# A change to a kernel

A Trainium2 kernel in Tile. Each change is traced through the code before it is run; then its result is given, and at the end why.

## The inputs

From the reference program:

~~~python
D_MODEL = 2048
BATCH = 1
SEQ = 256
DEPTH = 1
CHUNK = 64
Q_BLOCK = 128
D_PLE = 256
EPS = 1e-6
POOL_WIDTH = D_MODEL // 2
POOL_WINDOWS = (2, 4, 8, 16)
POOL_GROUPS = len(POOL_WINDOWS)
POOL_GROUP_WIDTH = POOL_WIDTH // POOL_GROUPS
V_HEAD = 128
MLA_HEADS = (D_MODEL // 2) // V_HEAD
MLA_WIDTH = MLA_HEADS * V_HEAD
QK_NOPE = 128
QK_ROPE = 64
QK_HEAD = QK_NOPE + QK_ROPE
Q_LORA = 512
KV_LORA = 512
ROPE_THETA = 10000.0
MIX_WIDTH = POOL_WIDTH + MLA_WIDTH
IN_COLS = POOL_WIDTH + Q_LORA + KV_LORA + QK_ROPE
PEER_HEADS = 8
PEER_NKEYS = 128
PEER_EXPERTS = PEER_NKEYS * PEER_NKEYS
PEER_DKEY = 256
PEER_HALF = PEER_DKEY // 2
PEER_TOPK = 16
PEER_TOK_BLOCK = 128
N_ATT_HEADS = 8
HEAD_DIM = 128
ATT_WIDTH = N_ATT_HEADS * HEAD_DIM
MOBA_BLOCK = 256
MOBA_TOPK = 3
Q_CHUNK = 128
N_SGU_GROUPS = 8
SGU_GROUP_DIM = 128
SGU_WIDTH = N_SGU_GROUPS * SGU_GROUP_DIM
SGU_CHUNK = 128
IN_WIDTH = 4 * ATT_WIDTH + 3 * SGU_WIDTH + 2 * D_MODEL
NEG_INF = -1e30
def setup_inputs(seed=0):
    out = dict(first_inputs(seed))
    for name, value in second_inputs(seed + 1).items():
        if name != "x":
            out[name + "_2"] = value
    return out
def setup_inputs(seed=0):
    import zlib
    import numpy as np
    out = dict(_drawn_inputs(seed))
    spreads = {}
    factors = {'mix_norm_gain': 3.028,
     'q_lat_gain': 8.0,
     'kv_lat_gain': 6.671,
     'q_norm_gain': 8.0,
     'k_norm_gain': 7.377,
     'ple_norm_gain': 193.078,
     'norm_g_2': 8.0,
     'q_norm_g_2': 34.932,
     'k_norm_g_2': 90.876,
     'sgu_norm_g_2': 24.292,
     'b_spatial_2': 9.861,
     'ffn_norm_gain': 4.114}
    for name, (base, spread) in spreads.items():
        noise = np.random.default_rng([zlib.crc32(name.encode()), seed]).standard_normal(out[name].shape)
        drawn = base * np.exp(spread * noise) if base else spread * noise
        out[name] = __import__('jax').numpy.asarray(drawn.astype(out[name].dtype))
    for name, factor in factors.items():
        out[name] = (out[name] * factor).astype(out[name].dtype)
    return out
~~~

## The kernel

This version passes the check below. Parts that the changes do not touch are left out, as marked.

~~~python
import math
from contextlib import ExitStack
import numpy as np
import concourse.bass as bass
import concourse.tile as tile
from concourse import mybir
from concourse._compat import with_exitstack
from concourse.masks import make_identity
F32 = mybir.dt.float32
F32R = mybir.dt.float32r
BF16 = mybir.dt.bfloat16
I32 = mybir.dt.int32
U32 = mybir.dt.uint32
AF = mybir.ActivationFunctionType
OP = mybir.AluOpType
AX = mybir.AxisListType.X
EPS = 1e-6
GC1 = math.sqrt(2.0 / math.pi)
GC3 = GC1 * 0.044715
NEG = -3.0e38
FH = 64
class Background:
    def __init__(self):
        self.gens, self.credit = [], 0.0
    def add(self, g):
        self.gens.append(g)
    def one(self):
        if not self.gens:
            return 0.0
        try:
            c = next(self.gens[0])
            return 1.0 if c is None else c
        except StopIteration:
            self.gens.pop(0)
            return 0.0
    def run(self, budget):
        self.credit = min(self.credit, 0.0) + budget
        while self.credit > 0 and self.gens:
            self.credit -= self.one()
    def drain(self):
        while self.gens:
            self.one()
        self.credit = 0.0
class Stream:
    def __init__(self):
        self.steps, self.ip, self.im = [], 0, 0
    def prep(self):
        while self.ip < len(self.steps) and self.ip <= self.im + self.steps[self.ip].la:
            self.steps[self.ip].prep()
            self.ip += 1
    def adv(self, n, bg=None, budget=1.0):
        for _ in range(n):
            self.prep()
            self.steps[self.im].mm()
            self.im += 1
            if bg is not None:
                bg.run(budget)
def pipelined(stages, n, cost):
    for i in range(n + len(stages) - 1):
        for s in reversed(range(len(stages))):
            if 0 <= i - s < n:
                stages[s](i - s)
        yield cost
@with_exitstack
def tile_kernel(ctx: ExitStack, tc: tile.TileContext, A, out, dbg=None):
    nc = tc.nc
    V, S, T, G, SP = nc.vector, nc.scalar, nc.tensor, nc.gpsimd, nc.sync
    PS = bass.MemoryType.PSUM
    dbg = dbg or {}
    const = ctx.enter_context(tc.tile_pool(name="const", bufs=1))
    wp = ctx.enter_context(tc.tile_pool(name="wp", bufs=1))
    xp = ctx.enter_context(tc.tile_pool(name="xp", bufs=1))
    psp = ctx.enter_context(tc.tile_pool(name="psp", bufs=4, space=PS))
    ctx.enter_context(tc.manual_schedule())
    def raw_tile():
        return wp.tile([128, 2048], F32, tag="raw", name="raw", bufs=3)
    def wh_tile():
        return wp.tile([128, 512], F32R, tag="wh", name="wh", bufs=8)
    def wl_tile():
        return wp.tile([128, 512], F32R, tag="wl", name="wl", bufs=8)
    def bank(tag):
        return psp.tile([128, 512], F32, tag=tag, name=tag)
    def dump(name, ap):
        if name in dbg:
            SP.dma_start(dbg[name], ap)
    def split(hi, lo, src):
        S.activation(hi, src, AF.Copy)
        V.tensor_tensor(lo, src, hi.bitcast(F32), op=OP.subtract)
    def split_scaled(hi, lo, src, col):
        S.activation(hi, src, AF.Copy, scale=col)
        V.scalar_tensor_tensor(lo, src, col, hi.bitcast(F32), op0=OP.mult, op1=OP.subtract)
    def rsqrt(y, m, n):
        ti = const.tile([128, 16], I32, tag="rs_i", name="rs_i", bufs=2)
        b = const.tile([128, 16], F32, tag="rs_b", name="rs_b", bufs=2)
        ti, b = ti[:, :n], b[:, :n]
        V.tensor_scalar(ti, m.bitcast(I32), 1, None, op0=OP.logical_shift_right)
        V.tensor_scalar(y.bitcast(I32), ti, -1.0, 1597463007.0, op0=OP.mult, op1=OP.add)
        for _ in range(3):
            V.scalar_tensor_tensor(b, y, -0.5, m, op0=OP.mult, op1=OP.mult)
            V.tensor_tensor(b, b, y, op=OP.mult)
            V.scalar_tensor_tensor(y, b, 1.5, y, op0=OP.add, op1=OP.mult)
    def rms_r(y, ssq, n, inv):
        m = const.tile([128, 16], F32, tag="rs_m", name="rs_m", bufs=2)[:, :n]
        V.tensor_scalar(m, ssq, inv, EPS, op0=OP.mult, op1=OP.add)
        rsqrt(y, m, n)
    h = const.tile([128, 2, 2048], F32, name="h")
    ident = const.tile([128, 128], F32, name="ident")
    make_identity(nc, ident)
    gc = const.tile([128, 92], F32, name="gc")
    gst = const.tile([16, 128], F32, name="gst")
# ... lines 111 to 114 left out
    pt = bank("ms")
# ... lines 116 to 118 left out
    def gains_gen():
        g2t = const.tile([76, 128], F32, name="gst2")
# ... lines 121 to 137 left out
        for _ in range(6):
            yield 1.5
        pt = bank("ms")
        T.transpose(pt[:, :76], g2t, ident[:76, :76])
        S.activation(gc[:, 16:92], pt[:, :76], AF.Copy)
        yield 0.3
    def gcol(name, k=0):
        return gc[:, cols[name] + k:cols[name] + k + 1]
    def bcast(ap, n):
        return bass.AP(tensor=ap.tensor, offset=ap.offset, ap=[[0, 128], [1, n]])
    junk = const.tile([128, 512], BF16, name="junk")
    strm = Stream()
    bg = Background()
    class GStep:
        def __init__(self, g, k):
            self.g, self.k = g, k
            self.la = 2 if len(g.chunks) < 3 else 1
        def prep(self):
            g, k = self.g, self.k
            if k % g.kper == 0:
                n = min(g.kper, g.nk - k)
                raw = raw_tile()[:, :n * g.ncols].rearrange("p (k c) -> p k c", k=n)
                src = g.W[(g.k0 + k) * 128:(g.k0 + k + n) * 128, g.col0:g.col0 + g.ncols]
                SP.dma_start(raw, src.rearrange("(k p) c -> p k c", p=128))
                g.raw = raw
            raw = g.raw[:, k % g.kper, :]
            self.w = []
            for c0, sz in g.chunks:
                hi, lo = wh_tile()[:, :sz], wl_tile()[:, :sz]
                split(hi, lo, raw[:, c0:c0 + sz])
                self.w.append((hi, lo))
        def mm(self):
            g, k = self.g, self.k
            if k == 0:
                g.acc = [[bank(g.tags[c]) for c in range(len(g.chunks))] for tb in range(2)]
            first, last = k == 0, k == g.nk - 1
            for tb in range(2):
# ... lines 175 to 189 left out
    C1024 = [(0, 512), (512, 512)]
    def gemm(W, nk, col0, chunks, lhs, evac, k0=0, kper=2, tags=("acc", "acc", "ms"), after=None):
        g = Group()
        g.W, g.nk, g.col0, g.chunks, g.lhs, g.evac, g.k0, g.kper, g.tags, g.after = (
            W, nk, col0, chunks, lhs, evac, k0, kper, tags, after)
        g.ncols = sum(s for _, s in chunks)
        for k in range(nk):
            strm.steps.append(GStep(g, k))
    xt = {}
    def new_xt():
        xt["h"] = xp.tile([128, 16, 256], F32R, tag="xh", name="xh")
        xt["l"] = xp.tile([128, 16, 256], F32R, tag="xl", name="xl")
    def lhs_pair(hi, lo):
        return lambda k, tb: (hi()[:, k, tb * 128:(tb + 1) * 128], lo()[:, k, tb * 128:(tb + 1) * 128])
    lhs_x = lhs_pair(lambda: xt["h"], lambda: xt["l"])
    def transposed(src, col, hi, lo, j, n=2):
        pt = bank("ms")
        for kk in range(n):
            for tb in range(2):
                k = n * j + kk
                T.transpose(pt[:, kk * 256 + tb * 128:kk * 256 + (tb + 1) * 128],
                            src[:, tb, k * 128:(k + 1) * 128], ident)
        for kk in range(n):
            k = n * j + kk
            split_scaled(hi[:, k, :], lo[:, k, :], pt[:, kk * 256:(kk + 1) * 256], col(k))
    def xt_gen(gname, j0, j1):
        for j in range(j0, j1):
            transposed(h, lambda k: gcol(gname, k), xt["h"], xt["l"], j)
            yield
    def flat(t):
        return t.rearrange("p a b -> p (a b)")
    def small(name, n):
        return const.tile([128, n], F32, name=name)
    ssp = {n: const.tile([128, 2, 4], F32, name=f"ss_{n}") for n in ("mix", "ffn", "ple", "n2")}
    rr = {n: small(f"r_{n}", 2) for n in ("mix", "ffn", "ple", "n2")}
    def square_part(name, tb, c0):
        S.activation(junk, h[:, tb, c0:c0 + 512], AF.Square, accum_out=ssp[name][:, tb, c0 // 512:c0 // 512 + 1])
    def finish_r(name):
        ss = const.tile([128, 2], F32, tag="ss2", name="ss2", bufs=2)
        V.tensor_reduce(ss, ssp[name], AX, OP.add)
        rms_r(rr[name], ss, 2, 1.0 / 2048)
    p1 = ExitStack()
    mx = p1.enter_context(tc.tile_pool(name="mx", bufs=1))
    def m8(shape, dt=F32, name="m8"):
        return mx.tile(shape, dt, tag="m8", name=name, bufs=7)
    lat = m8([128, 2, 1024], name="lat")
    krope = mx.tile([128, 2, 64], F32, name="krope")
    xpool = m8([128, 2, 1024], name="xpool")
    band = m8([128, 4, 384], name="band")
    r_lat = mx.tile([128, 4], F32, name="r_lat")
    L = {}
    tabs = {n: mx.tile([128, 2, 64], F32, name=n) for n in ("qc", "qs", "kc", "ks")}
    def ev_lat(tb, c0, sz, ps):
        r = rr["mix"][:, tb:tb + 1]
        n = min(sz, 1024 - c0)
        S.activation(lat[:, tb, c0:c0 + n], ps[:, :n], AF.Copy, scale=r)
        if n < sz:
            S.activation(krope[:, tb], ps[:, n:sz], AF.Copy, scale=r)
    def ev_pool(tb, c0, sz, ps):
        S.activation(xpool[:, tb, c0:c0 + sz], ps, AF.Copy, scale=rr["mix"][:, tb:tb + 1])
    def ev_q(i):
        def f(tb, c0, sz, ps):
            S.activation(L["q"][tb].rearrange("p h d -> p (h d)")[:, 768 * i + c0:768 * i + c0 + sz], ps, AF.Copy,
                         scale=r_lat[:, tb:tb + 1])
        return f
    def ev_kv(base):
        def f(tb, c0, sz, ps):
            S.activation(L["kv"][:, tb].rearrange("p h d -> p (h d)")[:, base + c0:base + c0 + sz], ps, AF.Copy,
                         scale=r_lat[:, 2 + tb:3 + tb])
        return f
    def ev_h(base, ss=None):
        def f(tb, c0, sz, ps):
            d = h[:, tb, base + c0:base + c0 + sz]
            V.tensor_tensor(d, ps, d, op=OP.add)
            if ss:
                square_part(ss, tb, base + c0)
        return f
    gemm(A["w_in"][0], 16, 1024, [(0, 384), (384, 352), (736, 352)], lhs_x, ev_lat, kper=1)
    C512 = [(0, 512)]
    def ev_pool_at(base):
        return lambda tb, c0, sz, ps: ev_pool(tb, base + c0, sz, ps)
    gemm(A["w_in"][0], 16, 0, C512, lhs_x, ev_pool_at(0), kper=4)
# ... lines 272 to 289 left out
    def setup_gen():
        rg = mx.tile([128, 2, 64], F32, name="rg")
        G.dma_start(rg[:, 0], bcast(A["q_norm_gain"][0, 128:192], 64))
        G.dma_start(rg[:, 1], bcast(A["k_norm_gain"][0, 128:192], 64))
        posi = mx.tile([128, 2], I32, name="posi")
        G.dma_start(posi, A["positions"][0].rearrange("(b p) -> p b", p=128))
        inv = mx.tile([128, 32], F32, name="inv")
# ... lines 297 to 310 left out
        V.tensor_scalar(ge, dlt, 0.0, None, op0=OP.is_ge)
        V.tensor_scalar(eq, dlt, 0.0, None, op0=OP.is_equal)
# ... lines 313 to 319 left out
        posf = mx.tile([128, 2], F32, name="posf")
        V.tensor_copy(posf, posi)
        ang = mx.tile([128, 2, 32], F32, name="ang")
        for tb in range(2):
            V.tensor_scalar(ang[:, tb], inv, posf[:, tb:tb + 1], None, op0=OP.mult)
        yield 0.5
        MAGIC = 12582912.0
# ... lines 327 to 329 left out
        trig = mx.tile([128, 2, 2, 32], F32, name="trig")
        kk = mx.tile([128, 2, 32], F32, name="kk")
# ... lines 332 to 353 left out
    def mixstat_gen():
        for c in range(4):
            for tb in range(2):
                square_part("mix", tb, c * 512)
                yield 0.5
        finish_r("mix")
        yield 1.5
# ... lines 361 to 370 left out
    ssl = mx.tile([128, 6], F32, name="ssl")
# ... lines 372 to 381 left out
        for tb in range(2):
# ... lines 383 to 388 left out
    for _ in range(16):
# ... lines 390 to 396 left out
    L["kv"] = mx.tile([128, 2, 8, 256], F32, name="kv")
    def pool_gen():
        dT = xp.tile([128, 8, 256], F32, tag="xh", name="dT")
        wpool = L["wpool"]
        yp = xp.tile([128, 2, 8, 256], F32R, tag="xl", name="yp")
# ... lines 402 to 423 left out
    qkr = {n: mx.tile([128, 4, 256], F32, name=n) for n in ("qTr", "kTr")}
    rqk = {n: mx.tile([128, 2, 8], F32, name=n) for n in ("rq", "rk")}
    ssh = mx.tile([128, 2, 8], F32, name="ssh")
    sqp = mx.tile([128, 8, 64], F32, name="sqp")
    def sumsq(src, n):
        for tb in range(2):
            for hd in range(8):
                S.activation(junk[:, :n], src[tb][:, hd, 0:n], AF.Square, accum_out=ssh[:, tb, hd:hd + 1])
            yield 0.5
    def rotate(dst, x, ct, st, tmp):
        n = x.shape[1]
        cb = ct[:, None, :].to_broadcast([128, n, 64])
        sb = st[:, None, :].to_broadcast([128, n, 64])
        V.tensor_tensor(dst, x, cb, op=OP.mult)
        V.tensor_tensor(tmp, x, sb, op=OP.mult)
        V.tensor_tensor(dst[:, :, 0:32], dst[:, :, 0:32], tmp[:, :, 32:64], op=OP.subtract)
        V.tensor_tensor(dst[:, :, 32:64], dst[:, :, 32:64], tmp[:, :, 0:32], op=OP.add)
    def nope_T(dst, src, colname, hd):
        pt = bank("ms")
        for i in range(2):
            for tb in range(2):
                T.transpose(pt[:, i * 256 + tb * 128:i * 256 + (tb + 1) * 128], src[tb][:, hd + i, 0:128], ident)
        S.activation(dst[:, hd:hd + 2, :].rearrange("p a b -> p (a b)"), pt, AF.Copy, scale=gcol(colname))
    def rope_T(dst, rot, j):
        pt = bank("ms")
        for i in range(2):
            for tb in range(2):
                T.transpose(pt[:, i * 256 + tb * 128:i * 256 + (tb + 1) * 128],
                            rot[:, tb, 4 * j + 2 * i:4 * j + 2 * i + 2, :].rearrange("p a b -> p (a b)"), ident)
        V.tensor_copy(dst[:, 2 * j:2 * j + 2, :].rearrange("p a b -> p (a b)"), pt)
# ... lines 454 to 462 left out
        for tb in range(2):
# ... lines 464 to 472 left out
    krot = mx.tile([128, 2, 64], F32, name="krot")
# ... lines 474 to 482 left out
        for tb in range(2):
# ... lines 484 to 486 left out
        for tb in range(2):
# ... lines 488 to 490 left out
        for tb in range(2):
# ... lines 492 to 500 left out
    mask1 = mx.tile([128, 256], F32, name="mask1")
    G.memset(mask1, 0.0)
    G.memset(mask1[0:64, 192:256], -1e30)
    def softmax(pool, s, ps, rcol, mask, n):
        V.scalar_tensor_tensor(s[:, :n], ps, rcol, mask[:, 256 - n:256], op0=OP.mult, op1=OP.add)
        nm = pool.tile([128, 2], F32, tag="nm", name="nm", bufs=6)
        V.tensor_reduce(nm[:, 0:1], s[:, :n], AX, OP.max, negate=True)
        return nm
    def softmax2(s, nm, n):
        S.activation(s[:, :n], s[:, :n], AF.Exp, bias=nm[:, 0:1], accum_out=nm[:, 1:2])
        V.reciprocal(nm[:, 1:2], nm[:, 1:2])
        S.activation(s[:, :n], s[:, :n], AF.Copy, scale=nm[:, 1:2])
    def probs_T(pool, s0, s1):
        pt = bank("ms")
        T.transpose(pt[:, 0:128], s0[:, 0:128], ident)
        T.transpose(pt[:, 128:256], s1[:, 0:128], ident)
        T.transpose(pt[:, 256:384], s1[:, 128:256], ident)
        pT = pool.tile([128, 384], F32, tag="pT", name="pT", bufs=2)
        S.activation(pT, pt[:, 0:384], AF.Copy)
        return pT
    odone = [0]
    def att_gen():
        rq, kv = rqk["rq"], L["kv"]
        sv, nv, pv = {}, {}, {}
        def scores(hd):
            r, i = 64 * (hd % 2), hd // 2
            ps = bank("ms")
            for tb in range(2):
                n = 128 * (tb + 1)
                o = ps[:, tb * 256:tb * 256 + n]
                T.matmul(o, qkn["qTn"][:, hd, tb * 128:(tb + 1) * 128], qkn["kTn"][:, hd, 0:n], start=True, stop=False)
                T.matmul(o, qkr["qTr"][r:r + 64, i, tb * 128:(tb + 1) * 128], qkr["kTr"][r:r + 64, i, 0:n],
                         start=False, stop=True)
            sv[hd] = [mx.tile([128, 256], F32, tag=f"s{tb}", name=f"s{tb}", bufs=3) for tb in range(2)]
            nv[hd] = [softmax(mx, sv[hd][tb], ps[:, tb * 256:tb * 256 + 128 * (tb + 1)], rq[:, tb, hd:hd + 1], mask1,
                              128 * (tb + 1)) for tb in range(2)]
        def exps(hd):
            for tb in range(2):
                softmax2(sv[hd][tb], nv[hd][tb], 128 * (tb + 1))
        def probs(hd):
            pv[hd] = probs_T(mx, *sv[hd])
        def outs(hd):
            po = bank("ms")
            T.matmul(po[:, 0:256], kv[:, 0, hd, 128:256], pv[hd][:, 0:256], start=True, stop=False)
            T.matmul(po[:, 128:256], kv[:, 1, hd, 128:256], pv[hd][:, 256:384], start=False, stop=True)
            split(ot["h"][:, hd, :], ot["l"][:, hd, :], po[:, 0:256])
            odone[0] = hd + 1
# ... lines 548 to 583 left out
    tk = p2.enter_context(tc.tile_pool(name="tk", bufs=1))
    big = p2.enter_context(tc.tile_pool(name="big", bufs=1))
    PT = big.tile([128, FH, 256], F32, name="PT")
    pq2 = [PT[:, FH - 24 + 8 * i:FH - 16 + 8 * i, :].rearrange("p a b -> p (a b)").rearrange("p (b c) -> p b c", b=2)
           for i in range(2)]
    skT = PT[:, FH - 8:FH, :].rearrange("p a b -> p (a b)").rearrange("p (s n) -> p s n", s=16)
    def t1(dt, name):
        return tk.tile([128, 256], dt, tag="t1", name=name, bufs=5)
    def g2(shape, dt=F32, name="g2"):
        return tk.tile(shape, dt, tag="g2", name=name, bufs=5)
    iota = tk.tile([128, 16], F32, name="iota")
    G.iota(iota, pattern=[[1, 16]], base=0, channel_multiplier=0, allow_small_or_imprecise_dtypes=True)
    r_bc = tk.tile([128, 256], F32, name="r_bc")
    iota8 = tk.tile([128, 128, 8], BF16, name="iota8")
    G.iota(iota8, pattern=[[1, 128], [0, 8]], base=0, channel_multiplier=0, allow_small_or_imprecise_dtypes=True)
    eT = tk.tile([128, 2, 256], BF16, name="eT")
    gT = tk.tile([128, 3, 256], BF16, name="gT")
    vsel2 = [tk.tile([128, 8, 16], F32, name=f"vsel{s}") for s in range(2)]
    i122 = [[tk.tile([128, 8, 16], F32, name=f"i{s}{b}") for s in range(2)] for b in range(2)]
    csel2 = [tk.tile([128, 8, 16], U32, name=f"csel{s}") for s in range(2)]
    esel = [tk.tile([128, 128], F32, name=f"e{s}") for s in range(2)]
    gsel = tk.tile([128, 128], F32, name="gsel")
    PP = {}
    def ev_pq(i):
        def f(tb, c0, sz, ps):
            S.activation(pq2[i][:, tb, c0:c0 + sz], ps, AF.Copy, scale=rr["ffn"][:, tb:tb + 1])
        return f
    for i in range(2):
        gemm(A["w_pq"][0], 16, 1024 * i, C1024, lhs_x, ev_pq(i))
    state = {"fdone": 0, "tdone": 0}
    class UStep:
        def __init__(self, half, f):
            self.half, self.f = half, f
            self.la = 0 if half and not f else 1
        def prep(self):
            e = (self.half * FH + self.f) * 128
            raw = raw_tile()[:, 0:2048]
            SP.dma_start(raw, A["expert_u"][0, e:e + 128, :])
            self.u = []
            for q in range(4):
                pt = bank("ms")
                for i in range(4):
                    k = 4 * q + i
                    T.transpose(pt[:, i * 128:(i + 1) * 128], raw[:, k * 128:(k + 1) * 128], ident)
                hi, lo = wh_tile(), wl_tile()
                split(hi, lo, pt)
                self.u.append((hi, lo))
        def mm(self):
            acc = bank("acc")[:, 0:256]
            for k in range(16):
                hi, lo = self.u[k // 4]
# ... lines 635 to 640 left out
            S.activation(a, acc, AF.Square)
            S.activation(a, a, AF.Copy, scale=GC3, bias=GC1)
            V.tensor_tensor(a, a, acc, op=OP.mult)
            pend.append((self.f, acc, a))
    pend = []
    def u_finish():
        if not pend:
            return
        f, x, a = pend.pop()
        S.activation(a, a, AF.Tanh)
        td = state["tdone"]
        if td:
            V.scalar_tensor_tensor(a[:, :td], a[:, :td], 1.0, x[:, :td], op0=OP.add, op1=OP.mult)
            V.tensor_tensor(PT[:, f, :td], a[:, :td], PT[:, f, :td], op=OP.mult)
        if td < 256:
            V.scalar_tensor_tensor(PT[:, f, td:], a[:, td:], 1.0, x[:, td:], op0=OP.add, op1=OP.mult)
        state["fdone"] = f + 1
    class VStep:
        la = 1
        acc = None
        def __init__(self, half, f):
            self.half, self.f = half, f
        def prep(self):
            e = (self.half * FH + self.f) * 128
            raw = raw_tile()[:, 0:2048]
            SP.dma_start(raw, A["expert_v"][0, e:e + 128, :])
            ph = t1(F32R, "ph")
            pl = t1(F32R, "pl")
            split(ph, pl, PT[:, self.f, :])
            self.p = (ph, pl)
            self.w = []
            for c in range(4):
                hi, lo = wh_tile(), wl_tile()
                split(hi, lo, raw[:, c * 512:(c + 1) * 512])
                self.w.append((hi, lo))
        def mm(self):
            first, last = self.f == 0, self.f == FH - 1
            if first:
                VStep.acc = [[bank("acc" if tb == 0 else "ms") for c in range(4)] for tb in range(2)]
# ... lines 680 to 687 left out
            if last:
                for tb in range(2):
                    for c in range(4):
                        d = h[:, tb, c * 512:(c + 1) * 512]
                        V.tensor_tensor(d, VStep.acc[tb][c], d, op=OP.add)
                        if self.half == 1:
                            square_part("ple", tb, c * 512)
    for half in range(2):
        for f in range(FH):
            strm.steps.append(UStep(half, f))
        for f in range(FH):
            strm.steps.append(VStep(half, f))
    def sk_gen():
        sk = raw_tile().rearrange("p (a b) -> p a b", a=16)
        S.dma_start(sk[:, 0:8], A["sub_k1"][0].rearrange("h n d -> n h d"))
        S.dma_start(sk[:, 8:16], A["sub_k2"][0].rearrange("h n d -> n h d"))
        yield
        yield
        yield
        yield
        for j in range(4):
            pt = bank("ms")
            for i in range(4):
                T.transpose(pt[:, i * 128:(i + 1) * 128], sk[:, 4 * j + i, :], ident)
            V.tensor_copy(skT[:, 4 * j:4 * j + 4, :].rearrange("p a b -> p (a b)"), pt)
            yield
        pt = bank("ms")
        for tb in range(2):
            T.transpose(pt[:, tb * 128:(tb + 1) * 128], rr["ffn"][:, tb:tb + 1].to_broadcast([128, 128]), ident)
        V.tensor_copy(r_bc, pt[:, 0:256])
        yield
    def p_gen():
        pin = g2([128, 2, 256], name="pin")
        S.dma_start(pin, A["p"][0, 0].rearrange("(b p) c -> p b c", p=128))
        PP["h"] = g2([128, 2, 256], F32R, "pph")
        PP["l"] = g2([128, 2, 256], F32R, "ppl")
        yield
        yield
        yield
        pt = bank("ms")
        for kk in range(2):
            for tb in range(2):
                T.transpose(pt[:, kk * 256 + tb * 128:kk * 256 + (tb + 1) * 128],
                            pin[:, tb, kk * 128:(kk + 1) * 128], ident)
        split(flat(PP["h"]), flat(PP["l"]), pt)
        yield
    def scores_gen(grp):
        for h2 in range(2):
            qT = []
            for i in range(2):
                hd = 2 * h2 + i
                pt = bank("ms")
                for side in range(2):
                    for tb in range(2):
                        c0 = hd * 256 + side * 128
                        T.transpose(pt[:, side * 256 + tb * 128:side * 256 + (tb + 1) * 128],
                                    pq2[grp][:, tb, c0:c0 + 128], ident)
                t = g2([128, 2, 256], name="qT")
                S.activation(t.rearrange("p a b -> p (a b)"), pt, AF.Copy)
                qT.append(t)
                yield 0.5
            for tb in range(2):
                ps = bank("ms")
                for i in range(2):
                    for side in range(2):
                        T.matmul(ps[:, (2 * i + side) * 128:(2 * i + side + 1) * 128],
                                 qT[i][:, side, tb * 128:(tb + 1) * 128],
                                 skT[:, side * 8 + 4 * grp + 2 * h2 + i, :], start=True, stop=True)
                s = g2([128, 4, 128], name="sc")
                S.activation(s.rearrange("p a b -> p (a b)"), ps, AF.Copy)
                yield 0.5
                yield from topk_pair(tb, 4 * grp + 2 * h2, s)
    def top16(vals, idx, src, n):
        tmp = g2([128, 256], name="mr")[:, :n]
        V.max(vals[:, 0:8], src)
        V.max_index(idx[:, 0:8], vals[:, 0:8], src)
        V.match_replace(tmp, vals[:, 0:8], src, NEG)
        V.max(vals[:, 8:16], tmp)
        V.max_index(idx[:, 8:16], vals[:, 8:16], tmp)
    def topk_pair(tb, h0, s):
        vsel, i12, csel = vsel2[tb], i122[tb], csel2[tb]
        for i in range(2):
            hd = h0 + i
            v12 = tk.tile([128, 2, 16], F32, tag="v12", name="v12", bufs=2)
            ix = tk.tile([128, 2, 16], U32, tag="ix", name="ix", bufs=2)
# ... lines 773 to 781 left out
    def topk_gen(tb):
        vsel, i12, csel = vsel2[tb], i122[tb], csel2[tb]
        ci = csel.rearrange("p a b -> p (a b)")
        rc = tk.tile([128, 128], U32, tag="rc", name="rc", bufs=2)
        rf = tk.tile([128, 8, 16], F32, tag="rf", name="rf", bufs=2)
        for side in range(2):
            if side == 0:
                V.tensor_scalar(rc, ci, 4, None, op0=OP.logical_shift_right)
            else:
                V.tensor_scalar(rc, ci, 15, None, op0=OP.bitwise_and)
            V.tensor_copy(rf.rearrange("p a b -> p (a b)"), rc)
            for h2 in range(4):
                oh = g2([128, 2, 16, 16], name="oh")
                hs = slice(2 * h2, 2 * h2 + 2)
                V.tensor_tensor(oh, rf[:, hs][:, :, :, None].to_broadcast([128, 2, 16, 16]),
                                iota[:, None, None, :].to_broadcast([128, 2, 16, 16]), op=OP.is_equal)
                V.tensor_tensor(oh, oh, i12[side][:, hs][:, :, None, :].to_broadcast([128, 2, 16, 16]), op=OP.mult)
                V.tensor_reduce(esel[side][:, 32 * h2:32 * h2 + 32].rearrange("p (a b) -> p a b", a=2), oh, AX, OP.add)
                yield 1.9
        g3 = gsel.rearrange("p (a b) -> p a b", a=8)
        V.tensor_tensor(g3, vsel, vsel[:, :, 0:1].to_broadcast([128, 8, 16]), op=OP.subtract)
        S.activation(gsel, gsel, AF.Exp)
        sm = tk.tile([128, 8], F32, tag="sm", name="sm", bufs=2)
        V.tensor_reduce(sm, g3, AX, OP.add)
        V.reciprocal(sm, sm)
        V.scalar_tensor_tensor(g3, g3, 0.5, sm[:, :, None].to_broadcast([128, 8, 16]), op0=OP.mult, op1=OP.mult)
        yield
        pt = bank("ms")
        for i, src in enumerate((esel[0], esel[1], gsel)):
            T.transpose(pt[:, i * 128:(i + 1) * 128], src, ident)
        tt = slice(tb * 128, (tb + 1) * 128)
        S.activation(eT[:, :, tt], pt[:, 0:256].rearrange("p (a b) -> p a b", a=2), AF.Copy)
        S.activation(gT[:, 0, tt], pt[:, 256:384], AF.Copy)
        rest = t1(F32, "rest")
        V.tensor_tensor(rest[:, 0:128], pt[:, 256:384], gT[:, 0, tt], op=OP.subtract)
        V.tensor_copy(gT[:, 1, tt], rest[:, 0:128])
        V.tensor_tensor(gT[:, 2, tt], rest[:, 0:128], gT[:, 1, tt], op=OP.subtract)
        dump(f"e1_{tb}", esel[0])
        dump(f"e2_{tb}", esel[1])
        dump(f"g_{tb}", gsel)
        yield
    def gate_gen(half):
        if half:
            V.tensor_scalar(eT[:, 0, :], eT[:, 0, :], -float(FH), None, op0=OP.add)
        def one_hots(b):
            t = slice(8 * b, 8 * b + 8)
            o2 = g2([128, 128, 8], BF16, "o2")
            o1 = tk.tile([128, FH, 8], BF16, tag="o1", name="o1", bufs=1)
            o3 = tk.tile([128, 3, FH, 8], BF16, tag="o3", name="o3", bufs=2)
            V.tensor_tensor(o2, iota8, eT[:, 1:2, t].to_broadcast([128, 128, 8]), op=OP.is_equal)
            V.tensor_tensor(o1, iota8[:, 0:FH], eT[:, 0:1, t].to_broadcast([128, FH, 8]), op=OP.is_equal)
            V.tensor_tensor(o3, o1[:, None].to_broadcast([128, 3, FH, 8]),
                            gT[:, :, None, t].to_broadcast([128, 3, FH, 8]), op=OP.mult)
            return o2, o3
        def products(oh):
            acc = bank("acc")
            o2, o3 = oh
            for j in range(8):
                for i in range(3):
                    T.matmul(acc[:, j * FH:(j + 1) * FH], o2[:, :, j], o3[:, i, :, j], start=(i == 0), stop=(i == 2))
            return acc
        def place(b, acc):
            fd = state["fdone"]
            av = acc.rearrange("p (t f) -> p f t", f=FH)
            tt = slice(8 * b, 8 * b + 8)
            if fd:
                V.tensor_tensor(PT[:, 0:fd, tt], av[:, 0:fd], PT[:, 0:fd, tt], op=OP.mult)
            if fd < FH:
                S.activation(PT[:, fd:FH, tt], av[:, fd:FH], AF.Copy)
            state["tdone"] = 8 * b + 8
        oh = one_hots(0)
        acc = None
        yield
        for b in range(32):
            if acc is not None:
                place(b - 1, acc)
            acc = products(oh)
            if b < 31:
                oh = one_hots(b + 1)
            yield 3.2
        place(31, acc)
        yield
    def xs_gen():
        for k in range(16):
            x = t1(F32, "xs")
            V.tensor_tensor(x, xt["h"][:, k, :].bitcast(F32), xt["l"][:, k, :].bitcast(F32), op=OP.add)
            V.tensor_tensor(x, x, r_bc, op=OP.mult)
            split(xt["h"][:, k, :], xt["l"][:, k, :], x)
            yield 1.0
    for _ in range(3):
        bg.one()
        strm.adv(1)
    bg.add(sk_gen())
    strm.adv(13, bg, 2)
    bg.drain()
    bg.add(scores_gen(0))
    xs = Background()
    xs.add(xs_gen())
    for k in range(16):
        strm.adv(1, bg, 0.7)
        xs.one()
    bg.add(scores_gen(1))
    bg.add(topk_gen(0))
    bg.add(topk_gen(1))
    bg.add(gate_gen(0))
    strm.adv(FH - 1, bg, 3.3)
    bg.drain()
    strm.adv(1)
    u_finish()
    strm.adv(FH)
    state.update(fdone=0, tdone=0)
    bg.add(gate_gen(1))
    bg.add(p_gen())
    strm.adv(FH - 1, bg, 3.3)
    bg.drain()
    strm.adv(1)
    u_finish()
    pp = None
    def ev_pp(tb, c0, sz, ps):
        S.activation(pp[:, tb, c0:c0 + sz], ps, AF.Copy, scale=0.5)
    def ev_gate(base):
        def f(tb, c0, sz, ps):
            t = g2([128, 512], name="gt")
            S.activation(t, ps, AF.Tanh, scale=rhalf[:, tb:tb + 1])
            V.scalar_tensor_tensor(t, t, 1.0, pp[:, tb, c0:c0 + sz], op0=OP.add, op1=OP.mult)
            d = h[:, tb, base + c0:base + c0 + sz]
            V.tensor_tensor(d, d, t, op=OP.add)
            square_part("n2", tb, base + c0)
        return f
    rhalf = small("rhalf", 2)
    lhs_pp = lhs_pair(lambda: PP["h"], lambda: PP["l"])
    for i in range(2):
        gemm(A["w_ple_proj"][0], 2, 1024 * i, C1024, lhs_pp, ev_pp)
        gemm(A["w_ple_gate"][0], 16, 1024 * i, C1024, lhs_x, ev_gate(1024 * i))
    strm.adv(FH)
    dump("h2", h)
    if "stop2" in dbg:
        return
    pp = PT[:, 0:8, :].rearrange("p a b -> p (a b)").rearrange("p (b c) -> p b c", b=2)
    strm.adv(2)
    finish_r("ple")
    V.tensor_scalar(rhalf, rr["ple"], 0.5, None, op0=OP.mult)
    new_xt()
    bg.add(xt_gen("ple", 0, 8))
    bg.one()
    bg.one()
    strm.adv(16, bg)
    bg.drain()
    strm.adv(2)
    x_old = dict(xt)
    xn2 = {}
    strm.adv(16)
    p2.close()
    dump("h3", h)
    new_xt()
    bg.add(xt_gen("n2", 0, 8))
    bg.one()
    bg.one()
    finish_r("n2")
    p3 = ExitStack()
    b8 = p3.enter_context(tc.tile_pool(name="b8", bufs=1))
    r2 = rr["n2"]
    r2h = small("r2h", 2)
    V.tensor_scalar(r2h, r2, 0.5, None, op0=OP.mult)
    def t8(dt=F32):
        return b8.tile([128, 2048], dt, tag="b8", name="b8", bufs=9)
    B = {}
    def nat(n):
        return B[n].rearrange("p (b c) -> p b c", b=2)
    def get(n, tb):
        return B[n].rearrange("p (b h d) -> p b h d", b=2, d=128)[:, tb]
    def ev_plain(n):
        def f(tb, c0, sz, ps):
            if n not in B:
                B[n] = t8()
            S.activation(nat(n)[:, tb, c0:c0 + sz], ps, AF.Copy, scale=r2[:, tb:tb + 1])
        return f
    def ev_tanh(n):
        def f(tb, c0, sz, ps):
            if n not in B:
                B[n] = t8()
            S.activation(nat(n)[:, tb, c0:c0 + sz], ps, AF.Tanh, scale=r2h[:, tb:tb + 1])
        return f
    def gelu_gen(n):
        for tb in range(2):
            for c in range(2):
                x = nat(n)[:, tb, c * 512:(c + 1) * 512]
                a = b8.tile([128, 512], F32, tag="ga2", name="ga2", bufs=3)
                S.activation(a, x, AF.Square)
                V.tensor_scalar(a, a, GC3, GC1, op0=OP.mult, op1=OP.add)
                V.tensor_tensor(a, a, x, op=OP.mult)
                yield
                S.activation(a, a, AF.Tanh)
                V.scalar_tensor_tensor(x, a, 1.0, x, op0=OP.add, op1=OP.mult)
                yield
    def silu_gen(n):
        for tb in range(2):
            for c in range(2):
                x = nat(n)[:, tb, c * 512:(c + 1) * 512]
                a = b8.tile([128, 512], F32, tag="ga2", name="ga2", bufs=3)
                S.activation(a, x, AF.Tanh, scale=0.5)
                V.scalar_tensor_tensor(x, a, 1.0, x, op0=OP.add, op1=OP.mult)
                yield
    ss8 = b8.tile([128, 2, 8], F32, name="ss8")
    rq2 = b8.tile([128, 2, 8], F32, name="rq2")
    rk2 = b8.tile([128, 2, 8], F32, name="rk2")
    rv2 = b8.tile([128, 2, 8], F32, name="rv2")
    def head_ss(n):
        for tb in range(2):
            for c in range(2):
                a = b8.tile([128, 512], F32, tag="ga2", name="ga2", bufs=3)
                S.activation(a, nat(n)[:, tb, c * 512:(c + 1) * 512], AF.Square)
                V.tensor_reduce(ss8[:, tb, 4 * c:4 * c + 4], a.rearrange("p (h d) -> p h d", d=128), AX, OP.add)
    def qstat_gen():
        head_ss("q")
        yield
        rms_r(flat(rq2), flat(ss8), 16, 1.0 / 128)
        V.tensor_scalar(flat(rq2), flat(rq2), 128 ** -0.5, None, op0=OP.mult)
        yield
    def kstat_gen():
        head_ss("k")
        yield
        rms_r(flat(rk2), flat(ss8), 16, 1.0 / 128)
        yield
        for tb in range(2):
            V.tensor_tensor(get("k", tb), get("k", tb), rk2[:, tb][:, :, None].to_broadcast([128, 8, 128]), op=OP.mult)
            yield
    mask2 = b8.tile([128, 256], F32, name="mask2")
# ... lines 1010 to 1012 left out
    sgain = b8.tile([128, 128], F32, name="sgain")
    wsT = b8.tile([128, 8, 128], F32, name="wsT")
    def ws_gen():
        S.dma_start(sgain, bcast(A["sgu_norm_g_2"][0], 128))
        w = b8.tile([128, 8, 128], F32, name="wsn")
        S.dma_start(w, A["w_spatial_2"][0].rearrange("g t s -> t g s"))
        yield
        yield
        yield
        for j in range(2):
            pt = bank("ms")
            for i in range(4):
                T.transpose(pt[:, i * 128:(i + 1) * 128], w[:, 4 * j + i, :], ident)
            d = wsT[:, 4 * j:4 * j + 4, :]
            V.tensor_copy(flat(d), pt)
            G.affine_select(d, d, pattern=[[0, 4], [1, 128]], compare_op=OP.is_ge, fill=0.0, base=0,
                            channel_multiplier=-1)
            yield
    def att2_gen():
        B["att"] = t8()
        for hd in range(8):
# ... lines 1034 to 1037 left out
            qk = b8.tile([128, 2, 256], F32, tag="qk", name="qk", bufs=2)
# ... lines 1039 to 1046 left out
            s = [b8.tile([128, 256], F32, tag=f"s{tb}", name=f"s{tb}", bufs=2) for tb in range(2)]
# ... lines 1048 to 1062 left out
    TT = {}
    def to_T(n, src, scale):
        TT[n + "h"], TT[n + "l"] = t8(F32R), t8(F32R)
        hi, lo = (TT[n + x].rearrange("p (k t) -> p k t", k=8) for x in "hl")
# ... lines 1067 to 1078 left out
    def ya_gen():
        for tb in range(2):
            V.tensor_tensor(nat("att")[:, tb], nat("att")[:, tb], nat("za")[:, tb], op=OP.mult)
            yield
        dump("att", nat("att"))
        yield from to_T("a", "att", 0.5)
    def vnorm_gen():
        head_ss("vb")
        yield
        rms_r(flat(rv2), flat(ss8), 16, 0.25 / 128)
        V.tensor_scalar(flat(rv2), flat(rv2), 0.5, None, op0=OP.mult)
        yield
        for tb in range(2):
            for g in range(8):
                x = get("vb", tb)[:, g, :]
                V.scalar_tensor_tensor(x, x, rv2[:, tb, g:g + 1], sgain, op0=OP.mult, op1=OP.mult)
            yield
    def sgu_gen():
        for tb in range(2):
# ... lines 1098 to 1112 left out
    def on(*gens):
        def f():
            for g in gens:
                bg.add(g())
        return f
    W2 = A["w_in_2"][0]
    for n, i, ev, after in (
        ("q", 0, ev_plain, on(qstat_gen)),
        ("k", 1, ev_plain, on(kstat_gen)),
        ("v", 2, ev_plain, on(att2_gen)),
        ("za", 3, ev_plain, on(lambda: silu_gen("za"))),
        ("vb", 5, ev_plain, on(lambda: gelu_gen("vb"), vnorm_gen, ya_gen)),
# ... lines 1125 to 1132 left out
    def ev_ya(i):
        def f(tb, c0, sz, ps):
            d = nat(f"ga{i}")[:, tb, c0:c0 + sz]
            V.scalar_tensor_tensor(d, d, 1.0, ps, op0=OP.add, op1=OP.mult)
        return f
    def ev_yb(i):
        def f(tb, c0, sz, ps):
            d = nat(f"gb{i}")[:, tb, c0:c0 + sz]
            a = nat(f"ga{i}")[:, tb, c0:c0 + sz]
            V.scalar_tensor_tensor(d, d, 1.0, ps, op0=OP.add, op1=OP.mult)
            V.tensor_tensor(a, a, d, op=OP.add)
        return f
    def pair_T(n):
        return lhs_pair(lambda: TT[n + "h"].rearrange("p (k t) -> p k t", k=8),
                        lambda: TT[n + "l"].rearrange("p (k t) -> p k t", k=8))
    for i in range(2):
        gemm(A["w_proj_a_2"][0], 8, 1024 * i, C1024, pair_T("a"), ev_ya(i))
        gemm(A["w_proj_b_2"][0], 8, 1024 * i, C1024, pair_T("b"), ev_yb(i))
    def ev_out(base):
        def f(tb, c0, sz, ps):
            d = h[:, tb, base + c0:base + c0 + sz]
            V.scalar_tensor_tensor(d, ps, 0.5, d, op0=OP.mult, op1=OP.add)
            SP.dma_start(out[0, tb * 128:(tb + 1) * 128, base + c0:base + c0 + sz], d)
        return f
    for i in range(2):
        gemm(A["w_out_2"][0], 16, 1024 * i, C1024, lhs_x, ev_out(1024 * i))
    strm.adv(8, bg)
    bg.drain()
    bg.add(ws_gen())
    strm.adv(8, bg)
    strm.adv(16 * 10, bg, 1)
    bg.drain()
    if "att" in dbg:
        dump("q2", nat("ga0"))
    mt = {}
    def merged_gen(i, j0, j1):
        for j in range(j0, j1):
            pt = bank("ms")
            for kk in range(2):
                for tb in range(2):
                    k = 2 * j + kk
                    T.transpose(pt[:, kk * 256 + tb * 128:kk * 256 + (tb + 1) * 128],
                                nat(f"ga{i}")[:, tb, k * 128:(k + 1) * 128], ident)
            k0 = 8 * i + 2 * j
            split(flat(xt["h"][:, k0:k0 + 2, :]), flat(xt["l"][:, k0:k0 + 2, :]), pt)
            yield
    strm.adv(16)
    new_xt()
    bg.add(merged_gen(0, 0, 4))
    strm.adv(8, bg)
    bg.drain()
    strm.adv(8)
    bg.add(merged_gen(1, 0, 4))
    bg.run(1)
    strm.adv(8, bg)
    bg.drain()
    strm.adv(24)
    p3.close()
_INS = ['x', 'p', 'positions', 'mix_norm_gain', 'w_in', 'w_pool', 'pool_scale', 'q_lat_gain', 'kv_lat_gain', 'w_uq',
        'w_ukv', 'q_norm_gain', 'k_norm_gain', 'w_out', 'ffn_norm_gain', 'w_pq', 'sub_k1', 'sub_k2', 'expert_u',
        'expert_v', 'ple_norm_gain', 'w_ple_gate', 'w_ple_proj', 'norm_g_2', 'w_in_2', 'q_norm_g_2', 'k_norm_g_2',
        'sgu_norm_g_2', 'w_spatial_2', 'b_spatial_2', 'w_proj_a_2', 'w_proj_b_2', 'w_out_2']
_OUT = (1, 256, 2048)
def kernel(**inputs):
# ... lines 1197 to 1200 left out
    for name in _INS:
        a = np.ascontiguousarray(inputs[name])
        arrays[f"in_{name}_dram"] = a
        aps[name] = nc.dram_tensor(f"in_{name}_dram", a.shape, mybir.dt.from_np(a.dtype), kind="ExternalInput").ap()
    out = nc.dram_tensor("out_0_dram", _OUT, F32, kind="ExternalOutput").ap()
# ... lines 1206 to 1210 left out
~~~

## The check

Each version is built for the chip and then run in the instruction-level simulator with its race detector on. The run must end, and the outputs must be finite and agree with the reference within bounds. A version can fail by a data race, a semaphore race, a deadlock, NaN or inf, wrong values, a read of memory that it has not written, or a refusal by the build. The simulator fills memory that was never written with NaN and refuses most reads of bytes that still belong to an earlier tile. Tile gives a tile its slot at its first write; tiles of one tag take their slots in the order in which the code first writes them, while other ready work may be reordered; a deadlock over slots is found when the kernel is built.

## Change 1, to the kernel above

~~~diff
--- before.py
+++ after.py
@@ -46,6 +46,8 @@
         self.steps, self.ip, self.im = [], 0, 0
     def prep(self):
         while self.ip < len(self.steps) and self.ip <= self.im + self.steps[self.ip].la:
+            if sum(s.nw for s in self.steps[self.im:self.ip + 1]) > 8:
+                break
             self.steps[self.ip].prep()
             self.ip += 1
     def adv(self, n, bg=None, budget=1.0):
@@ -151,7 +153,8 @@
     class GStep:
         def __init__(self, g, k):
             self.g, self.k = g, k
-            self.la = 2 if len(g.chunks) < 3 else 1
+            self.la = 3
+            self.nw = len(g.chunks)
         def prep(self):
             g, k = self.g, self.k
             if k % g.kper == 0:
@@ -606,12 +609,16 @@
     PP = {}
     def ev_pq(i):
         def f(tb, c0, sz, ps):
-            S.activation(pq2[i][:, tb, c0:c0 + sz], ps, AF.Copy, scale=rr["ffn"][:, tb:tb + 1])
+            if i:
+                S.activation(pq2[i][:, tb, c0:c0 + sz], ps, AF.Copy)
+            else:
+                S.activation(pq2[i][:, tb, c0:c0 + sz], ps, AF.Copy, scale=rr["ffn"][:, tb:tb + 1])
         return f
     for i in range(2):
         gemm(A["w_pq"][0], 16, 1024 * i, C1024, lhs_x, ev_pq(i))
     state = {"fdone": 0, "tdone": 0}
     class UStep:
+        nw = 4
         def __init__(self, half, f):
             self.half, self.f = half, f
             self.la = 0 if half and not f else 1
@@ -657,6 +664,7 @@
         state["fdone"] = f + 1
     class VStep:
         la = 1
+        nw = 4
         acc = None
         def __init__(self, half, f):
             self.half, self.f = half, f
@@ -701,6 +709,10 @@
         sk = raw_tile().rearrange("p (a b) -> p a b", a=16)
         S.dma_start(sk[:, 0:8], A["sub_k1"][0].rearrange("h n d -> n h d"))
         S.dma_start(sk[:, 8:16], A["sub_k2"][0].rearrange("h n d -> n h d"))
+        pt = bank("ms")
+        for tb in range(2):
+            T.transpose(pt[:, tb * 128:(tb + 1) * 128], rr["ffn"][:, tb:tb + 1].to_broadcast([128, 128]), ident)
+        V.tensor_copy(r_bc, pt[:, 0:256])
         yield
         yield
         yield
@@ -711,11 +723,6 @@
                 T.transpose(pt[:, i * 128:(i + 1) * 128], sk[:, 4 * j + i, :], ident)
             V.tensor_copy(skT[:, 4 * j:4 * j + 4, :].rearrange("p a b -> p (a b)"), pt)
             yield
-        pt = bank("ms")
-        for tb in range(2):
-            T.transpose(pt[:, tb * 128:(tb + 1) * 128], rr["ffn"][:, tb:tb + 1].to_broadcast([128, 128]), ident)
-        V.tensor_copy(r_bc, pt[:, 0:256])
-        yield
     def p_gen():
         pin = g2([128, 2, 256], name="pin")
         S.dma_start(pin, A["p"][0, 0].rearrange("(b p) c -> p b c", p=128))
@@ -736,7 +743,7 @@
             qT = []
             for i in range(2):
                 hd = 2 * h2 + i
-                pt = bank("ms")
+                pt = bank("acc")
                 for side in range(2):
                     for tb in range(2):
                         c0 = hd * 256 + side * 128
@@ -747,7 +754,7 @@
                 qT.append(t)
                 yield 0.5
             for tb in range(2):
-                ps = bank("ms")
+                ps = bank("acc")
                 for i in range(2):
                     for side in range(2):
                         T.matmul(ps[:, (2 * i + side) * 128:(2 * i + side + 1) * 128],
@@ -805,8 +812,8 @@
         V.tensor_reduce(sm, g3, AX, OP.add)
         V.reciprocal(sm, sm)
         V.scalar_tensor_tensor(g3, g3, 0.5, sm[:, :, None].to_broadcast([128, 8, 16]), op0=OP.mult, op1=OP.mult)
-        yield
-        pt = bank("ms")
+        yield 4.0
+        pt = bank("acc")
         for i, src in enumerate((esel[0], esel[1], gsel)):
             T.transpose(pt[:, i * 128:(i + 1) * 128], src, ident)
         tt = slice(tb * 128, (tb + 1) * 128)
@@ -851,14 +858,14 @@
             state["tdone"] = 8 * b + 8
         oh = one_hots(0)
         acc = None
-        yield
+        yield 4.0
         for b in range(32):
             if acc is not None:
                 place(b - 1, acc)
             acc = products(oh)
             if b < 31:
                 oh = one_hots(b + 1)
-            yield 3.2
+            yield 2.6
         place(31, acc)
         yield
     def xs_gen():
@@ -868,18 +875,24 @@
             V.tensor_tensor(x, x, r_bc, op=OP.mult)
             split(xt["h"][:, k, :], xt["l"][:, k, :], x)
             yield 1.0
-    for _ in range(3):
+    strm.adv(2)
+    for _ in range(4):
         bg.one()
         strm.adv(1)
     bg.add(sk_gen())
-    strm.adv(13, bg, 2)
-    bg.drain()
-    bg.add(scores_gen(0))
     xs = Background()
     xs.add(xs_gen())
-    for k in range(16):
-        strm.adv(1, bg, 0.7)
+    for k in range(6, 16):
+        bg.one()
+        if k >= 8:
+            xs.one()
+        strm.adv(1)
+    bg.drain()
+    bg.add(scores_gen(0))
+    for k in range(8):
         xs.one()
+        strm.adv(1, bg, 0.5)
+    strm.adv(8, bg, 1.3)
     bg.add(scores_gen(1))
     bg.add(topk_gen(0))
     bg.add(topk_gen(1))
@@ -892,18 +905,20 @@
     state.update(fdone=0, tdone=0)
     bg.add(gate_gen(1))
     bg.add(p_gen())
-    strm.adv(FH - 1, bg, 3.3)
+    strm.adv(FH - 1, bg, 1.6)
     bg.drain()
     strm.adv(1)
     u_finish()
     pp = None
-    def ev_pp(tb, c0, sz, ps):
-        S.activation(pp[:, tb, c0:c0 + sz], ps, AF.Copy, scale=0.5)
+    def ev_pp(base):
+        def f(tb, c0, sz, ps):
+            S.activation(pp[:, tb, base + c0:base + c0 + sz], ps, AF.Copy, scale=0.5)
+        return f
     def ev_gate(base):
         def f(tb, c0, sz, ps):
             t = g2([128, 512], name="gt")
             S.activation(t, ps, AF.Tanh, scale=rhalf[:, tb:tb + 1])
-            V.scalar_tensor_tensor(t, t, 1.0, pp[:, tb, c0:c0 + sz], op0=OP.add, op1=OP.mult)
+            V.scalar_tensor_tensor(t, t, 1.0, pp[:, tb, base + c0:base + c0 + sz], op0=OP.add, op1=OP.mult)
             d = h[:, tb, base + c0:base + c0 + sz]
             V.tensor_tensor(d, d, t, op=OP.add)
             square_part("n2", tb, base + c0)
@@ -911,32 +926,33 @@
     rhalf = small("rhalf", 2)
     lhs_pp = lhs_pair(lambda: PP["h"], lambda: PP["l"])
     for i in range(2):
-        gemm(A["w_ple_proj"][0], 2, 1024 * i, C1024, lhs_pp, ev_pp)
+        gemm(A["w_ple_proj"][0], 2, 1024 * i, C1024, lhs_pp, ev_pp(1024 * i))
+    for i in range(2):
         gemm(A["w_ple_gate"][0], 16, 1024 * i, C1024, lhs_x, ev_gate(1024 * i))
     strm.adv(FH)
     dump("h2", h)
     if "stop2" in dbg:
         return
-    pp = PT[:, 0:8, :].rearrange("p a b -> p (a b)").rearrange("p (b c) -> p b c", b=2)
+    pp = PT[:, 0:16, :].rearrange("p a b -> p (a b)").rearrange("p (b c) -> p b c", b=2)
     strm.adv(2)
     finish_r("ple")
     V.tensor_scalar(rhalf, rr["ple"], 0.5, None, op0=OP.mult)
     new_xt()
     bg.add(xt_gen("ple", 0, 8))
     bg.one()
+    strm.adv(1)
     bg.one()
+    strm.adv(1)
     strm.adv(16, bg)
     bg.drain()
-    strm.adv(2)
-    x_old = dict(xt)
-    xn2 = {}
-    strm.adv(16)
+    bg.add(xt_gen("n2", 0, 8))
+    strm.adv(1)
+    for j in range(4):
+        strm.adv(2)
+        bg.one()
+    strm.adv(7)
     p2.close()
     dump("h3", h)
-    new_xt()
-    bg.add(xt_gen("n2", 0, 8))
-    bg.one()
-    bg.one()
     finish_r("n2")
     p3 = ExitStack()
     b8 = p3.enter_context(tc.tile_pool(name="b8", bufs=1))
@@ -1156,10 +1172,13 @@
         return f
     for i in range(2):
         gemm(A["w_out_2"][0], 16, 1024 * i, C1024, lhs_x, ev_out(1024 * i))
-    strm.adv(8, bg)
+    strm.adv(2)
+    for j in range(4):
+        bg.one()
+        strm.adv(1)
     bg.drain()
     bg.add(ws_gen())
-    strm.adv(8, bg)
+    strm.adv(10, bg)
     strm.adv(16 * 10, bg, 1)
     bg.drain()
     if "att" in dbg:
@@ -1179,12 +1198,13 @@
     strm.adv(16)
     new_xt()
     bg.add(merged_gen(0, 0, 4))
-    strm.adv(8, bg)
+    strm.adv(2)
+    strm.adv(6, bg)
     bg.drain()
     strm.adv(8)
     bg.add(merged_gen(1, 0, 4))
-    bg.run(1)
-    strm.adv(8, bg)
+    strm.adv(2)
+    strm.adv(6, bg)
     bg.drain()
     strm.adv(24)
     p3.close()
~~~

### Trace

1. Diff, in order.
   - `Stream.prep`: a cap of 8 on the summed `nw` of prepared, unconsumed steps.
   - `GStep`: `la = 3`, `nw = len(g.chunks)`; `UStep` and `VStep`: `nw = 4`. Tags `wh`, `wl` (8 slots each) and `raw` (3).
   - `ev_pq(1)`: no `rr["ffn"]` scale.
   - `sk_gen`: `r_bc` is built before the first yield instead of last (tag `ms`).
   - `scores_gen`: `pt` and `ps` move from tag `ms` to tag `acc`. `topk_gen`: `pt` moves to `acc`, and a yield becomes 4.0.
   - `gate_gen`: yield costs change. The driver is reordered around `pq`, `sk_gen` and `xs_gen`.
   - `ev_pp(base)`: `pp` becomes `PT[:, 0:16]`, and both projections run before both gates.
   - `n2` transposes write the old `xt` during the second gate gemm; `x_old`, `xn2` and one `new_xt()` go.
   - Advance counts change for `w_in_2` and `merged_gen`.

2. Does the cap keep `wh`/`wl` within 8? With two chunks, steps im..im+3 sum to 4×2 = 8, which is not above 8, so four are prepared and eight slots are in use. With three chunks, two steps give 6 and a third gives 9, which breaks. For one chunk the limit is `la`, giving four. Two U or V steps give 8. When `ip == im` the sum is at most 4, so the loop always prepares the step that `mm` needs. Closed by `> 8: break`.

3. Is `raw` safe while `sk` holds one of three slots? `sk_gen` now gets one call per step, so about seven `pq` steps (three or four raws at `kper=2`) fall between its DMA and its fourth transpose group. If slots simply rotated, the third raw would want `sk`'s slot. The passing code shows that slots come from whichever is free: there `PP["h"]`/`PP["l"]` stay in `g2` (5 slots) across the four `gt` tiles of the first gate, which a strict rotation could not serve. Two free slots serve raws whose readers run in order. This one does not fail.

4. Is `xt` scaled exactly between its two readers? Steps 0–5 run first, then k = 6..15. Chunks 0..7 are scaled at k = 8..15, when `pq` 0 steps 0..7 are consumed. At k = 8, chunk 0 is scaled before step 8, which reads chunk 8. The next loop calls `xs.one()` for chunk 8..15 before `pq` 1 step 0..7, and `pq` 1 step 8 reads a chunk scaled by then. So `pq` 0 sees unscaled x with `rr` in its evacuation, and `pq` 1 sees scaled x without it: consistent.
   `r_bc` is written in `sk_gen`'s first call. The `xt_gen` items pending at this point are set up in left-out lines (548 to 583), so that exact call is not guessed at; k = 6, 7 and 8 each make a `bg.one()` before the first `xs.one()`, which leaves room for an exhausted generator.

5. Does `scores_gen(0)` have an `acc` bank? `psp` has `bufs=4`, so `acc` has four banks and `ms` four: all 8 of PSUM, as the Trainium skill's PSUM page counts them.
   `pq` 1 is `gemm(..., C1024, ...)` with default `tags=("acc", "acc", "ms")`. At k == 0, `g.acc = [[bank(g.tags[c]) for c in range(len(g.chunks))] for tb in range(2)]` makes 2×2 = 4 tiles, all tagged `acc`. They accumulate over 16 steps and are read by `ev_pq(1)` only with the last one. The matmul lines 175 to 189 are left out, but a 16-step accumulation begins in each tile at `first` and cannot be evacuated before `last`.

6. First trip of the new loop: `bg.add(scores_gen(0))`; k = 0: `xs.one()`, then `strm.adv(1, bg, 0.5)`. `adv` calls `mm()` for `pq` 1 step 0, whose matmuls take all four `acc` slots. Then `bg.run(0.5)` has credit 0.5 > 0 and calls `one()`: `pt = bank("acc")` and four `T.transpose`. This is a fifth live `acc` tile; the four `pq` 0 tiles must already be gone for `pq` 1 to have its slots.

7. What frees a slot? Only the `ev_pq(1)` activations, which need `pq` 1 step 15. The matmuls of steps 1..15 are issued on `T` after these transposes. The Trainium skill's tensor-engine page says that matmuls, of which a transpose is one, start and complete in program order, with only LDWEIGHTS pulled ahead. So transposes wait for a bank, step 1 waits behind the transposes, and the bank waits for step 15: a cycle.

8. Could the scheduler move the transposes after step 15? Nothing in steps 1..15 reads `qT`, so a free reordering would have no cycle. The kernel, however, enters `tc.manual_schedule()`, so the written order is the apparent order per engine. The passing code supports that reading: `self.la = 0 if half and not f else 1` keeps U's `ms` transposes from being written ahead of the last V step, whose accumulators hold all four `ms` banks. That guard is for exactly this pattern. Before the change, `scores_gen` used `ms`, which `pq` 1 does not touch.

9. Does it recur? Yes: steps 1..7 spend 0.5 each and steps 8..15 spend 1.3, so more transposes and the `ps` products ask for `acc` inside the same gemm. During the U phase there is one accumulator per step, so the same tag is serviceable there.

10. The `n2` rewrite: `adv(1)`, then `adv(2)` and an item four times. Item 0 overwrites chunks 0, 1 after gate steps 0..2; item 3 overwrites 6, 7 after steps 0..8. Columns 0..1023 of `h` are final after the first gate's evacuation. The later `adv(2)` uses chunks 0, 1, and items 4..7 precede steps 2..5. Holds.

11. `pp`: 16×256 = 4096 = 2×2048, and both bases fit; `PT` was last read by the final V preps. `merged_gen` items are issued after two `w_out_2`-ordered advances over whole groups; the operand arithmetic there, `to_T` included, is partly left out and is not judged.

12. Weighing: the arithmetic, the `xt` order and the slot cap hold. The fault met first is the fifth `acc` tile inside the `pq` 1 accumulation, certain if the order is the written one. The expected failure is a slot deadlock over PSUM banks, probably reported by the build; the remaining doubt is whether the scheduler may move those transposes behind step 15.

Verdict before the run: it deadlocks (chance of passing: 17 in 100).

### Result

The version deadlocked.

~~~text
DeadlockException: Deadlock detected!
Tile acc_3383 (needed by I-3384, InstMatmult from kernel.py::750) is waiting for a slot of tag 'acc' (without tag= or offset=, a tile's tag is its name) of pool 'psp' (bufs=4); all of that tag's slots are held by acc_3367, acc_3368, acc_3369, acc_3370.
Tile raw_3581 (needed by I-3582, InstDMACopy from kernel.py::164) is waiting for a slot of tag 'raw' (without tag= or offset=, a tile's tag is its name) of pool 'wp' (bufs=3); all of that tag's slots are held by raw_3395, raw_3461, raw_3529.
If the tiles on a line above must be live at the same time, raise bufs= for their tag or give some of them another tag.
  line 1226, in kernel: with tile.TileContext(nc) as tc:
~~~

## Trying a fix

Steps 5 to 7 found it: acc_3367 to acc_3370 fit the four `pq` 1 accumulators, and acc_3383, needed by I-3384, is the `pt` of `scores_gen(0)`. The waiting raw_3581 is likely only a consequence. Group 0 needs the other tag for both `pt` and `ps`.

~~~diff
--- before.py
+++ after.py
@@ -744,5 +744,5 @@
             for i in range(2):
                 hd = 2 * h2 + i
-                pt = bank("acc")
+                pt = bank("acc" if grp else "ms")
                 for side in range(2):
                     for tb in range(2):
@@ -755,5 +755,5 @@
                 yield 0.5
             for tb in range(2):
-                ps = bank("acc")
+                ps = bank("acc" if grp else "ms")
                 for i in range(2):
                     for side in range(2):
~~~

Group 0 now takes `ms`, of which `pq` 1 holds no bank, so its transposes no longer wait for step 15. Group 1 starts after step 15 and keeps `acc`, where U holds few banks at a time. Group 0 may overlap U's `ms` transposes, as in the passing kernel. The deadlock may have hidden a value fault from the early `strm.adv(2)`, whose chunks rest on left-out lines, but the printed counts agree. Chance of passing: 82 in 100.

The patched version passed the check.

The run confirms that the deadlock is gone and that the raw wait needed no patch of its own; the patched version was not run on a chip. For the check, the patch cures the fault: group 0 asks for no bank that `pq` 1 holds. It gives up only group 0's move to `acc`. No run tested the `pt` and `ps` hunks apart. Starting `scores_gen(0)` after `pq` 1 might also serve, at the cost of that overlap; no run tried it.

## Why change 1 failed

A tag's slots stay held until their tiles are released, and an accumulator is released only after its last step has been evacuated. Work written inside a gemm must therefore not ask for a tag whose slots that gemm holds in full, where the gemm's later steps come behind that work in an engine's order. The message names the waiting tile and the four holders; that the written order holds is inferred from `manual_schedule()`. Before the change, `scores_gen` took `ms`, which a two-chunk gemm with the default `tags` never takes.

On a chip. The build stops while the instructions are being ordered, so no program exists and nothing reaches a chip.

The trace in hindsight. Steps 5 to 7 decided it, and the run of the patched version bears them out.

Step 11 is false where it says "two `w_out_2`-ordered advances over whole groups". The advances are `strm.adv(2)`, two steps each; the first falls in an 8-step `w_proj_a_2` gemm, the second in a 16-step `w_out_2` gemm. The verdict did not rest on it.

Step 8's reading of `manual_schedule()` was an inference, and its doubt about moving the transposes is settled: they were not moved. Step 3 did not foresee the `raw` wait, but its subject was `sk`'s slot. Step 4 rested partly on left-out lines for the pending `xt_gen` items; step 11 left `to_T` unjudged.

To carry over. When background work in a manually scheduled kernel changes its PSUM tag or moves into another gemm, count the tiles of that tag which the gemm holds from its first step to its last, and check that the background tile still has a slot.
